# A change to a kernel

A Trainium2 kernel in raw Bass. Each change is traced through the code before it is run; then its result is given, and at the end why.

## The inputs

From the reference program:

~~~python
D_MODEL = 1024
BATCH = 1
SEQ = 512
DEPTH = 1
D_MIX = D_MODEL
A_HEADS = 8
A_HEAD_DIM = 64
A_WIDTH = A_HEADS * A_HEAD_DIM
IDX_HEADS = 8
IDX_DIM = 32
TOPK_MAX = 256
B_HEADS = 8
B_NOPE_DIM = 64
B_ROPE_DIM = 32
B_V_DIM = 64
B_WIDTH = B_HEADS * B_V_DIM
Q_LORA = 256
KV_LORA = 128
ROPE_THETA = 10000.0
Q_BLOCK = 128
DEEPNORM_ALPHA = (2 * DEPTH) ** 0.25
DEEPNORM_BETA = (8 * DEPTH) ** -0.25
LN_EPS = 1e-5
RMS_EPS = 1e-6
IN_SPLITS = (A_WIDTH, A_WIDTH, A_WIDTH, A_WIDTH, IDX_HEADS * IDX_DIM, IDX_DIM, IDX_HEADS,
             Q_LORA, KV_LORA, B_ROPE_DIM, B_WIDTH)
D_IN = sum(IN_SPLITS)
kernel_name = "hymba_dsa_mla_deepnorm_layer"
_drawn_inputs = setup_inputs
def setup_inputs(seed: int = 0) -> dict:
    key = jax.random.key(seed)
    ks = jax.random.split(key, 10)
    x = jax.random.normal(ks[0], (BATCH, SEQ, D_MODEL), jnp.float32)
    positions = jnp.broadcast_to(jnp.arange(SEQ, dtype=jnp.int32), (BATCH, SEQ))
    col_scale = jnp.concatenate([
        jnp.ones((2 * A_WIDTH,), jnp.float32),
        jnp.full((A_WIDTH,), DEEPNORM_BETA, jnp.float32),
        jnp.ones((D_IN - 3 * A_WIDTH,), jnp.float32)])
    w_in = jax.random.normal(ks[1], (DEPTH, D_MODEL, D_IN), jnp.float32) * (D_MODEL ** -0.5) * col_scale
    q_norm_g = 1.0 + 0.01 * jax.random.normal(ks[2], (DEPTH, Q_LORA), jnp.float32)
    w_uq = jax.random.normal(ks[3], (DEPTH, Q_LORA, B_HEADS * (B_NOPE_DIM + B_ROPE_DIM)), jnp.float32) * (Q_LORA ** -0.5)
    kv_norm_g = 1.0 + 0.01 * jax.random.normal(ks[4], (DEPTH, KV_LORA), jnp.float32)
    ukv_scale = jnp.concatenate([jnp.ones((B_NOPE_DIM,), jnp.float32),
                                 jnp.full((B_V_DIM,), DEEPNORM_BETA, jnp.float32)])
    w_ukv = (jax.random.normal(ks[5], (DEPTH, KV_LORA, B_HEADS, B_NOPE_DIM + B_V_DIM), jnp.float32)
             * (KV_LORA ** -0.5) * ukv_scale).reshape(DEPTH, KV_LORA, B_HEADS * (B_NOPE_DIM + B_V_DIM))
    w_out = jax.random.normal(ks[6], (DEPTH, D_MIX, D_MODEL), jnp.float32) * (D_MIX ** -0.5) * DEEPNORM_BETA
    ln_g = 1.0 + 0.01 * jax.random.normal(ks[7], (DEPTH, D_MODEL), jnp.float32)
    ln_b = 0.01 * jax.random.normal(ks[8], (DEPTH, D_MODEL), jnp.float32)
    return {"x": x, "positions": positions, "w_in": w_in, "q_norm_g": q_norm_g,
            "w_uq": w_uq, "kv_norm_g": kv_norm_g, "w_ukv": w_ukv, "w_out": w_out,
            "ln_g": ln_g, "ln_b": ln_b}
def setup_inputs(seed=0):
    import zlib
    import numpy as np
    out = dict(_drawn_inputs(seed))
    spreads = {}
    factors = {'q_norm_g': 8.0, 'w_uq': 3.33, 'kv_norm_g': 8.0, 'ln_g': 5.73, 'ln_b': 5.982}
    for name, (base, spread) in spreads.items():
        noise = np.random.default_rng([zlib.crc32(name.encode()), seed]).standard_normal(out[name].shape)
        drawn = base * np.exp(spread * noise) if base else spread * noise
        out[name] = __import__('jax').numpy.asarray(drawn.astype(out[name].dtype))
    for name, factor in factors.items():
        out[name] = (out[name] * factor).astype(out[name].dtype)
    return out
~~~

## The kernel

This version passes the check below. Parts that the changes do not touch are left out, as marked.

~~~python
import numpy as np
import concourse.bass as bass
from concourse import mybir
from contextlib import ExitStack
P = 128
SEQ, D_MODEL = 512, 1024
TT = SEQ // P
KT = D_MODEL // P
A_HEADS, A_DIM = 8, 64
A_WIDTH = A_HEADS * A_DIM
IDX_HEADS, IDX_DIM = 8, 32
TOP_K = min(256, SEQ // 4)
B_HEADS, NOPE, ROPE_D, V_DIM = 8, 64, 32, 64
# ... lines 14 to 18 left out
BANK = 512
FREQ_A, FREQ_B = A_DIM // 2, ROPE_D // 2
# ... lines 21 to 23 left out
def build(nc, x, xT, positions, freqs, w_in, q_norm_g, w_uq, kv_norm_g, w_ukv, w_out, ln_g, ln_b, out):
    f32, f32r, i32 = mybir.dt.float32, mybir.dt.float32r, mybir.dt.int32
    ACT, ALU = mybir.ActivationFunctionType, mybir.AluOpType
    c0 = 4 * A_WIDTH
    N_IDX = IDX_HEADS * IDX_DIM + IDX_DIM + IDX_HEADS
    N_LAT = Q_LORA + KV_LORA + ROPE_D
    GROUPS = [(c0, N_IDX), (c0 + N_IDX, N_LAT), (0, BANK), (A_WIDTH, BANK), (2 * A_WIDTH, BANK),
              (3 * A_WIDTH, BANK), (c0 + N_IDX + N_LAT, BANK)]
    G_IDX, G_LAT, G_Q, G_K, G_V, G_GA, G_GB = range(7)
# ... lines 33 to 37 left out
    LOADS = [(w_in_v[:, 2 * q:2 * q + 2, c:c + n], n) for c, n in GROUPS for q in range(KT // 2)]
    C_UQN = 2 * len(LOADS)
    LOADS.append((w_uq_v[:, :, 0:B_HEADS * NOPE], B_HEADS * NOPE))
    C_UQP = 2 * len(LOADS)
    LOADS.append((w_uq_v[:, :, B_HEADS * NOPE:B_HEADS * B_QK], B_HEADS * ROPE_D))
    C_UKN = 2 * len(LOADS)
    C_UKV = C_UKN + 1
    LOADS.append((w_ukv_v, BANK))
    C_OUT = 2 * len(LOADS)
    LOADS += [(w_out_v[:, k], BANK) for k in range(KT)]
# ... lines 48 to 50 left out
    def width(c):
        return LOADS[c // 2][1]
    ORDER = [3, 2, 1, 0]
    HEADS = A_HEADS
# ... lines 55 to 60 stand in the diff
        return v, m, h, (m + 1) * P
    O_AFTER = [NU_A + HEADS * (i + 1) + OT_AT - T_LAG for i in range(TT - 1)] + [NU]
    slots = []
    for u in range(NU + 1):
        if u < NU:
            slots.append(u)
        for i in range(TT):
            for b in range(2):
                if u == O_AFTER[i] + b * (i < TT - 1):
                    slots.append((i, b))
    OUT_AT = [NU_A + HEADS * (i + 1) + OT_AT + 2 for i in range(TT)]
# ... lines 72 to 77 stand in the diff
    x_hi = sb("x_hi", 0, [P, KT, SEQ], f32r)
    x_lo = sb("x_lo", 16, [P, KT, SEQ], f32r)
    qbT = sb("qbT", 0, [B_QK, B_HEADS, SEQ])
    kaT_swap = sb("kaT_swap", 178, [P, A_HEADS, SEQ], f32r)
    wo_lo_a = sb("wo_lo_a", 178, [P, KT // 2, 2, BANK], f32r)
    w_hi = sb("w_hi", 32, [P, RING, BANK], f32r)
    w_lo = sb("w_lo", 48, [P, RING, BANK], f32r)
    wo_hi = sb("wo_hi", 32, [P, KT, 2, BANK], f32r)
    w_raw = sb("w_raw", 64, [P, RING, BANK])
    qpe_tok = sb("qpe_tok", 76, [P, TT, B_HEADS * ROPE_D])
    x_res = sb("x_res", 64, [P, 2, D_MODEL])
    lng = sb("lng", 72, [P, D_MODEL])
    lnb = sb("lnb", 76, [P, D_MODEL])
    iqT = sb("iqT", 80, [P, IDX_HEADS, SEQ - P], f32r)
    ikT = sb("ikT", 92, [P, SEQ], f32r)
    latT_hi = sb("latT_hi", 80, [P, QL_T + 1, SEQ], f32r)
# ... lines 94 to 99 stand in the diff
    x_raw = sb("x_raw", 98, [P, KT, SEQ])
    iq_st = sb("iq_st", 98, [P, TT - 1, IDX_HEADS, 4, IDX_DIM])
    ik_st = sb("ik_st", 110, [P, TT, 4, IDX_DIM])
    kaT = sb("kaT", 98, [P, A_HEADS, SEQ], f32r)
    wo_lo_b = sb("wo_lo_b", 98, [P, KT // 2, 2, BANK], f32r)
    q_tok = sb("q_tok", 114, [P, TT, A_WIDTH])
    k_tok = sb("k_tok", 122, [P, TT, A_WIDTH])
    kbT = sb("kbT", 114, [B_QK, B_HEADS, SEQ])
    relu = sb("relu", 130, [P, 4, BANK])
    q_tmp = sb("q_tmp", 130, [P, 2, BANK])
    vb = sb("vb", 130, [P, TT, B_HEADS * V_DIM])
    idx_tok = sb("idx_tok", 138, [P, TT, N_IDX])
    lat_tok = sb("lat_tok", 143, [P, TT, N_LAT])
    gate = sb("gate", 138, [P, TT, D_MODEL])
# ... lines 114 to 131 stand in the diff
        return y_last if i == TT - 1 else y
    SCORE_AT = {1: 0, 2: 2 * P, 3: 5 * P}
    at = 0
    def col(n):
# ... lines 136 to 142 left out
    neg_max, row_sum, rinv = col(8), col(NU), col(HEADS)
    stats, aggr, rstd = col(24), col(3), col(1)
    minus_half, unused = col(2 * TT), col(1)
    with ExitStack() as ctx:
        ps = ctx.enter_context(nc.psum_tensor("ps", [P, 8, BANK], f32))
        acc, side = ps[:, 0:4], ps[:, 4:8]
        ps_o, ps_y, ps_s, ps_pT = ps[:, 0:2], ps[:, 2:4], ps[:, 4:6], ps[:, 6:8]
        def sem(name):
            return ctx.enter_context(nc.semaphore(name))
        x_loaded = [sem(f"x_loaded{i}") for i in range(5)]
        w_loaded = [sem(f"w_loaded{i}") for i in range(RPAIR)]
        pos_loaded, norm_g_loaded, ln_loaded = sem("pos_loaded"), sem("norm_g_loaded"), sem("ln_loaded")
        xres_loaded = [sem(f"xres_loaded{i}") for i in range(2)]
        kaT_swapped, kpe_copied, stored = sem("kaT_swapped"), sem("kpe_copied"), sem("stored")
        const_ready = sem("const_ready")
        x_hi_ready, x_lo_ready = sem("x_hi_ready"), sem("x_lo_ready")
        w_hi_ready, w_lo_ready = sem("w_hi_ready"), sem("w_lo_ready")
        warm_ready = sem("warm_ready")
        wo_hi_ready = sem("wo_hi_ready")
        wo_lo_ready = sem("wo_lo_ready")
        chunk_used = sem("chunk_used")
        acc_ready = sem("acc_ready")
        side_ready = sem("side_ready")
        acc_read = [sem(f"acc_read{i}") for i in range(4)]
        side_read = [sem(f"side_read{i}") for i in range(4)]
        trig_arg_ready, trig_ready = sem("trig_arg_ready"), sem("trig_ready")
        idx_split = sem("idx_split")
        relu_used = sem("relu_used")
        lat_ms_ready, lat_rs_ready = sem("lat_ms_ready"), sem("lat_rs_ready")
        lat_normed, lat_hi_ready = sem("lat_normed"), sem("lat_hi_ready")
        kpe_rotated, qpe_rotated = sem("kpe_rotated"), sem("qpe_rotated")
        q_step, q_rotated = sem("q_step"), sem("q_rotated")
        k_rotated = sem("k_rotated")
        a_hi_ready = sem("a_hi_ready")
        bias_ready = sem("bias_ready")
# ... lines 178 to 183 stand in the diff
        var_ready, rstd_ready = sem("var_ready"), sem("rstd_ready")
        dve_step = sem("dve_step")
        block = ctx.enter_context(nc.Block())
        F_IQ, F_IK = 0, 2 * (TT - 1)
        F_LOGIT = F_IK + 1
        F_LAT = F_LOGIT + (TT - 1) * IDX_HEADS
        F_QT = F_LAT + QL_T + 1
# ... lines 191 to 196 left out
        A_END = A_VB + TT
        A_QPET, A_KPET = A_END + 2, A_END + 6
        def seen(n):
            return 2 * (n // 4)
        def last_seen(fills, bank):
            return seen([n for n in fills if n % 4 == bank][-1]) + 2
        ACC_LAST = [last_seen([*range(A_END), A_QPET, A_QPET + 1, A_KPET], b) for b in range(4)]
        SIDE_LAST = [last_seen(range(F_END), b) for b in range(4)]
        def wait_chunk_used(eng, c):
            g, k = divmod(c, KT)
            if k < KT - 1:
                eng.wait_ge(chunk_used, (KT - 1) * g + k + 1)
            else:
                eng.wait_ge(acc_ready, TT * (g + 1))
        def wait_tok(eng, g, m):
            eng.wait_ge(acc_read[m], 2 * (g + 1))
# ... lines 213 to 218 stand in the diff
            else:
                eng.wait_ge(w_hi_ready, C_OUT + j - RING + 1)
        @block.sync
        def _(sp):
            def load(q):
                if q >= RPAIR and 2 * q < C_OUT + RING:
                    sp.wait_ge(w_lo_ready, 2 * (q - RPAIR) + 2)
                elif q >= RPAIR:
                    sp.wait_ge(w_lo_ready, C_OUT + q - RPAIR - C_OUT // 2 + 1)
                    sp.wait_ge(wo_lo_ready, q - RPAIR - C_OUT // 2 + 1)
                src, n = LOADS[q]
                s = 2 * (q % RPAIR)
                sp.dma_start(w_raw[:, s:s + 2, 0:n], src).then_inc(w_loaded[q % RPAIR], 16)
            xT_v = xT.rearrange("(k p) t -> p k t", p=P)
            for q, (a, b) in enumerate(((0, 1), (1, 2), (2, 4), (4, 6), (6, 8))):
# ... lines 234 to 243 left out
            for n in range(F_KT, F_END):
                sp.wait_ge(side_read[n % 4], seen(n) + 2)
                h = 2 * (n - F_KT)
                for a in range(2):
                    sp.dma_start(kaT_swap[A_DIM * a:A_DIM * (a + 1), h:h + 2, :].bitcast(f32),
                                 kaT[A_DIM * (1 - a):A_DIM * (2 - a), h:h + 2, :].bitcast(f32)).then_inc(kaT_swapped, 16)
# ... lines 250 to 252 left out
            sp.wait_ge(acc_read[2], ACC_LAST[2])
            sp.dma_start(kbT[NOPE:B_QK, 1:B_HEADS, :],
                         kbT[NOPE:B_QK, 0:1, :].broadcast_to([ROPE_D, B_HEADS - 1, SEQ])).then_inc(kpe_copied, 16)
# ... lines 256 to 259 left out
            sp.dma_start(lng[:, :], ln_g.broadcast_to([P, D_MODEL])).then_inc(ln_loaded, 16)
            sp.dma_start(lnb[:, :], ln_b.broadcast_to([P, D_MODEL])).then_inc(ln_loaded, 16)
# ... lines 262 to 273 left out
        def _(pool):
# ... lines 275 to 283 left out
            def rotate_queries(m):
# ... lines 285 to 288 left out
                src, t1, t2 = (v.rearrange("p (h a f) -> p h a f", a=2, f=FREQ_A)
# ... lines 290 to 293 left out
                for a in range(2):
                    pool.tensor_tensor(t1[:, :, a], src[:, :, a], cos, ALU.mult).then_inc(q_step, 1)
                    pool.tensor_tensor(t2[:, :, a], src[:, :, 1 - a], sin, ALU.mult).then_inc(q_step, 1)
                pool.wait_ge(q_step, 4 * (m + 1))
                pool.tensor_tensor(src[:, :, 0], t1[:, :, 0], t2[:, :, 0], ALU.subtract).then_inc(q_rotated, 1)
                pool.tensor_tensor(src[:, :, 1], t1[:, :, 1], t2[:, :, 1], ALU.add).then_inc(q_rotated, 1)
            for c in range(C_OUT):
# ... lines 301 to 303 left out
                pool.tensor_tensor(w_lo[:, s, 0:n], w_raw[:, s, 0:n], w_hi[:, s, 0:n], ALU.subtract).then_inc(w_lo_ready, 1)
# ... lines 305 to 308 left out
                if c in Q_ROTATE_AT:
                    rotate_queries(Q_ROTATE_AT.index(c))
            for m in range(TT):
# ... lines 312 to 316 left out
                n = B_HEADS * ROPE_D
                src, t1, t2 = (v.rearrange("p (h a f) -> p h a f", a=2, f=FREQ_B)
                               for v in (qpe_tok[:, m, :], tmp[:, 0, 0:n], tmp[:, 1, 0:n]))
                cos, sin = (trig[:, j, m, FREQ_A:NFREQ].unsqueeze(1).broadcast_to([P, B_HEADS, FREQ_B]) for j in (1, 0))
                for a in range(2):
                    pool.tensor_tensor(t1[:, :, a], src[:, :, a], cos, ALU.mult).then_inc(q_step, 1)
                    pool.tensor_tensor(t2[:, :, a], src[:, :, 1 - a], sin, ALU.mult).then_inc(q_step, 1)
# ... lines 324 to 329 stand in the diff
                wait_wo_hi(pool, c - C_OUT)
                if k == 0:
                    pool.wait_ge(scores_ready, NU_A)
                pool.tensor_tensor(wo_lo(k, 0), w_raw[:, c % RING, :], wo_hi[:, k, 0], ALU.subtract).then_inc(w_lo_ready, 1)
# ... lines 334 to 337 left out
        def _(act):
            act.dma_start(w_raw[:, 0:2, 0:N_IDX], LOADS[0][0]).then_inc(w_loaded[0], 16)
            def split_hi(c):
                n, s = width(c), c % RING
                act.wait_ge(w_loaded[(c // 2) % RPAIR], 16 * (c // 2 // RPAIR + 1))
                if c >= C_OUT:
                    k, half = divmod(c - C_OUT, 2)
                    dst = wo_hi[:, k, half]
                else:
                    dst = w_hi[:, s, 0:n]
                    if c >= RING:
                        wait_chunk_used(act, c - RING)
                act.activation(dst, w_raw[:, s, 0:n], ACT.Copy).then_inc(w_hi_ready, 1)
            def evac_group(g):
                dst = {G_IDX: idx_tok, G_LAT: lat_tok, G_Q: q_tok, G_K: k_tok, G_V: va}.get(g, gate)
                off = A_WIDTH if g == G_GB else 0
                n = GROUPS[g][1]
                if g == G_GA:
# ... lines 356 to 358 left out
                for m in range(TT):
                    act.wait_ge(acc_ready, TT * g + m + 1)
                    act.activation(dst[:, m, off:off + n], acc[:, m, 0:n],
                                   ACT.Silu if g in (G_GA, G_GB) else ACT.Copy).then_inc(acc_read[m], 2)
            for k in range(KT):
                act.wait_ge(x_loaded[k if k < 2 else 1 + k // 2], 16)
                act.activation(x_hi[:, k, :], x_raw[:, k, :], ACT.Copy).then_inc(x_hi_ready, 1)
                split_hi(k)
            def evac_idxT(n):
                act.wait_ge(side_ready, n + 1)
                if n < F_IK:
                    m, quad = divmod(n, 2)
                    dst = iqT[:, 4 * quad:4 * quad + 4, m * P:(m + 1) * P]
                else:
                    dst = ikT[:, :].rearrange("p (a b) -> p a b", a=4)
                act.activation(dst, side[:, n % 4].rearrange("p (a b) -> p a b", a=4), ACT.Copy).then_inc(side_read[n % 4], 2)
            def relu_unit(i):
                n, N = F_LOGIT + i, (2 + i // IDX_HEADS) * P
# ... lines 377 to 379 left out
                act.activation(relu[:, i % 4, 0:N], side[:, n % 4, 0:N], ACT.Relu, scale=IDX_DIM ** -0.5).then_inc(side_read[n % 4], 2)
# ... lines 381 to 387 left out
            def high_parts(first, i):
                dst, n = (qaT if first == F_QT else kaT), first + i
                act.wait_ge(side_ready, n + 1)
                for a in range(2):
                    rows = slice(A_DIM * a, A_DIM * (a + 1))
                    act.activation(dst[rows, 2 * i + a, :], side[rows, n % 4], ACT.Copy).then_inc(a_hi_ready, 1)
# ... lines 394 to 430 left out
            for m in range(TT):
                act.wait_ge(acc_ready, A_QPE + m + 1)
                act.activation(qpe_tok[:, m, :], acc[:, m, 0:B_HEADS * ROPE_D], ACT.Copy).then_inc(acc_read[m], 2)
            act.wait_ge(const_ready, 5)
            act.activation(unused, minus_half[:, 0:1], ACT.Exp)
            def evac_qpeT(j):
                quad, r = divmod(j, 2)
                act.wait_ge(acc_ready, A_END + quad + 1)
                ins = act.activation(qbT[NOPE:B_QK, 4 * quad + r, :], ps_y[32 * r:32 * r + 32, quad], ACT.Copy)
                if r == 1:
                    ins.then_inc(acc_read[2 + quad], 1)
            def exp_unit(u):
                N = unit(u)[3]
                act.wait_ge(masked_ready, u + 1)
                act.activation(probs[:, u % NPROBS, 0:N], probs[:, u % NPROBS, 0:N], ACT.Exp, bias=neg_max[:, u % 8:u % 8 + 1],
                               scale=-1.0, accum_out=row_sum[:, u:u + 1]).then_inc(probs_ready, 1)
            for first, dst in ((A_QN, qbT), (A_KN, kbT)):
                for p in range(4):
                    act.wait_ge(acc_ready, first + p + 1)
                    act.activation(dst[0:NOPE, 2 * p, :], acc[0:NOPE, p], ACT.Copy).then_inc(acc_read[p], 1)
# ... lines 451 to 453 left out
            for m in range(TT):
                act.wait_ge(acc_ready, A_VB + m + 1)
                act.activation(vb[:, m, :], acc[:, m], ACT.Copy).then_inc(acc_read[m], 2)
            def copy_probsT(u):
                N = unit(u)[3]
# ... lines 459 to 478 stand in the diff
                    evac_qpeT(u - PET_AT - 1)
                if u == PET_AT + 7:
                    act.wait_ge(acc_ready, A_END + 3)
# ... lines 482 to 489 stand in the diff
            def step(ins):
                ins.then_inc(dve_step, 1)
                count[0] += 1
                return count[0]
            def after(ins):
                dve.wait_ge(dve_step, step(ins))
            V = nc.vector
            def x_low(k):
                dve.wait_ge(x_loaded[k if k < 2 else 1 + k // 2], 16)
                dve.wait_ge(x_hi_ready, k + 1)
                V.tensor_tensor(x_lo[:, k, :], x_raw[:, k, :], x_hi[:, k, :], ALU.subtract).then_inc(x_lo_ready, 1)
# ... lines 501 to 510 left out
            after(V.tensor_copy(pos_f, pos_i[:, :]))
            for half in range(2):
                dst = ang[:, half * nt:(half + 1) * nt].rearrange("p (t f) -> p t f", t=TT)
                last = step(V.tensor_tensor(dst, pos_f.unsqueeze(2).broadcast_to([P, TT, NFREQ]),
                                            freq_sb[:, :].unsqueeze(1).broadcast_to([P, TT, NFREQ]), ALU.mult))
            dve.wait_ge(dve_step, last)
            for half in range(2):
                s = slice(half * nt, (half + 1) * nt)
                last = step(V.tensor_scalar(turns[:, s], ang[:, s], float(1 / two_pi), 0.25 * half, ALU.mult, ALU.add))
# ... lines 520 to 529 left out
            def rope(dst, src, m, heads, half, f0, wait=None):
# ... lines 531 to 551 left out
            for m in range(TT):
# ... lines 553 to 566 left out
                V.tensor_tensor(kst[:, 2:4].bitcast(f32r), k3, kst[:, 0:2], ALU.subtract).then_inc(idx_split, 1)
            dve.wait_ge(idx_split, TT)
            for m in range(TT):
                wait_tok(dve, G_LAT, m)
                for j, (a, b) in enumerate(((0, Q_LORA), (Q_LORA, Q_LORA + KV_LORA))):
                    src = lat_tok[:, m, a:b]
# ... lines 573 to 581 left out
            for m in range(TT):
                for j, (a, b) in enumerate(((0, Q_LORA), (Q_LORA, Q_LORA + KV_LORA))):
                    last = V.tensor_scalar(lat_tok[:, m, a:b], lat_tok[:, m, a:b], lat_r[:, 2 * m + j:2 * m + j + 1],
                                           None, ALU.mult).then_inc(lat_normed, 1)
# ... lines 586 to 589 left out
            for i in range((TT - 1) * IDX_HEADS):
                m, h = 1 + i // IDX_HEADS, i % IDX_HEADS
                N = (m + 1) * P
# ... lines 593 to 597 left out
                V.scalar_tensor_tensor(out=sc, in0=relu[:, i % 4, 0:N], scalar=iw[:, m * IDX_HEADS + h:m * IDX_HEADS + h + 1],
                                       in1=causal[:, SEQ - N:SEQ] if h == 0 else sc, op0=ALU.mult,
                                       op1=ALU.add).then_inc(relu_used, 1)
# ... lines 601 to 611 left out
            V.tensor_scalar(score[:, :], score[:, :], TAKEN, NEG, ALU.not_equal, ALU.mult).then_inc(bias_ready, 1)
            for t in range(QL_T + 1):
                n = F_LAT + t
                dve.wait_ge(lat_hi_ready, t + 1)
                V.scalar_tensor_tensor(out=latT_lo[:, t, :], in0=side[:, n % 4], scalar=gq[:, t:t + 1] if t < QL_T else gkv,
                                       in1=latT_hi[:, t, :], op0=ALU.mult, op1=ALU.subtract).then_inc(side_read[n % 4], 2)
# ... lines 618 to 621 left out
            for first, dst in ((F_QT, qaT), (F_KT, kaT)):
                for h in range(A_HEADS):
                    n, a = first + h // 2, h % 2
                    rows, low = slice(A_DIM * a, A_DIM * (a + 1)), slice(A_DIM * (1 - a), A_DIM * (2 - a))
                    dve.wait_ge(a_hi_ready, 2 * (n - F_QT) + a + 1)
                    ins = V.tensor_tensor(dst[low, h, :], side[rows, n % 4], dst[rows, h, :], ALU.subtract)
                    if a == 1:
                        ins.then_inc(side_read[n % 4], 2)
            def evac_qpeT(j):
# ... lines 631 to 633 left out
                if r == 1:
                    ins.then_inc(acc_read[2 + quad], 1)
            def mask_unit(u):
                v, m, h, N = unit(u)
                a = v < TT
                bias = spans[m - 1] if a and m > 0 else causal[:, SEQ - N:SEQ]
                scale = (A_DIM if a else B_QK) ** -0.5
                dve.wait_ge(scores_ready, u + 1)
                if u == 0:
                    dve.wait_ge(bias_ready, 1)
                if u >= NPROBS:
                    dve.wait_ge(transposed, slot_of[u - NPROBS] + 1)
                V.tensor_tensor_reduce(out=probs[:, u % NPROBS, 0:N], in0=ps_s[:, u % 2, 0:N], in1=bias, scale=-scale,
                                       scalar=3.0e38, op0=ALU.add, op1=ALU.min,
                                       accum_out=neg_max[:, u % 8:u % 8 + 1]).then_inc(masked_ready, 1)
            for first, dst in ((A_QN, qbT), (A_KN, kbT)):
                for p in range(4):
                    dve.wait_ge(acc_ready, first + p + 1)
                    V.tensor_copy(dst[0:NOPE, 2 * p + 1, :], acc[NOPE:P, p]).then_inc(acc_read[p], 1)
# ... lines 653 to 655 left out
            def normalise(v):
                dve.wait_ge(pv_done, HEADS * (v + 1))
                after(V.reciprocal(rinv, row_sum[:, HEADS * v:HEADS * (v + 1)]))
                V.tensor_tensor(o_norm[:, :].rearrange("p (h d) -> p h d", h=HEADS),
                                ps_o[:, v % 2].rearrange("p (h d) -> p h d", h=HEADS),
                                rinv.unsqueeze(2).broadcast_to([P, HEADS, A_DIM]), ALU.mult).then_inc(o_ps_read, 1)
            def apply_gate(v):
# ... lines 663 to 675 stand in the diff
                if j == 0:
                    dve.wait_ge(acc_ready, A_END)
                V.tensor_copy(wo_hi[:, j // 2, j % 2], w_raw[:, c % RING, :]).then_inc(wo_hi_ready, 1)
            def wo_low(k):
# ... lines 680 to 682 left out
                if k == 0:
                    dve.wait_ge(scores_ready, NU_A)
                V.tensor_tensor(wo_lo(k, 1), w_raw[:, c % RING, :], wo_hi[:, k, 1], ALU.subtract).then_inc(wo_lo_ready, 1)
            def ln_residual(i, b):
                cols, v = PIECES[i][b], y_of(i)
                src = out_ps(i, b)
# ... lines 689 to 693 left out
                V.scalar_tensor_tensor(out=v[:, cols], in0=x_res[:, i % 2, cols], scalar=ALPHA, in1=src,
                                       op0=ALU.mult, op1=ALU.add).then_inc(out_ps_read, 1)
                dve.wait_ge(out_ps_read, 2 * i + b + 1)
                n = BANK if i < TT - 1 else BANK // 2
                for a in range(cols.start // n, cols.stop // n):
                    step(V.bn_stats(stats[:, 6 * a:6 * a + 6], v[:, a * n:(a + 1) * n]))
            def ln_stats(i):
                dve.wait_ge(dve_step, count[0])
                after(V.bn_aggr(aggr[:, 0:2], stats[:, 0:12 if i < TT - 1 else 24]))
                V.tensor_scalar(aggr[:, 2:3], aggr[:, 1:2], LN_EPS, None, ALU.add).then_inc(var_ready, 1)
            def ln_centre(i, b):
# ... lines 705 to 707 left out
                step(V.scalar_tensor_tensor(out=v[:, cols], in0=v[:, cols], scalar=aggr[:, 0:1], in1=lng[:, cols],
                                            op0=ALU.subtract, op1=ALU.mult))
            def ln_scale(i, b):
# ... lines 711 to 713 left out
                V.scalar_tensor_tensor(out=v[:, cols], in0=v[:, cols], scalar=rstd, in1=lnb[:, cols],
                                       op0=ALU.mult, op1=ALU.add).then_inc(y_ready, 1)
# ... lines 716 to 718 left out
                        (u + 9, lambda: ln_centre(t, 0)), (u + 10, lambda: ln_centre(t, 1)),
                        (u + 10, lambda: ln_scale(t, 0)), (u + 11, lambda: ln_scale(t, 1))]
            for u in range(NU):
                if u >= 2:
# ... lines 723 to 732 stand in the diff
                    wo_high(u - WO_EARLY)
                if 0 <= u - NU_A < 4:
# ... lines 735 to 742 stand in the diff
                            take()
# ... lines 744 to 753 stand in the diff
                    ln_residual(t, b)
                ln_stats(t)
                for b in pieces:
                    ln_centre(t, b)
# ... lines 758 to 760 left out
        def _(pe):
            mm = nc.tensor.matmul
            def products(dst, pairs, start, stop):
                for j, (a, b) in enumerate(pairs):
                    ins = mm(dst, a, b, start=start and j == 0, stop=stop and j == len(pairs) - 1)
                return ins
            def group(g, beside=None):
                n = GROUPS[g][1]
                for k in range(KT):
                    c = KT * g + k
                    s = c % RING
                    if c == 0:
                        pe.wait_ge(x_hi_ready, 1)
                        pe.wait_ge(w_hi_ready, 1)
                        for j, (xp, wp) in enumerate(((x_hi, w_hi), (x_lo, w_hi), (x_hi, w_lo))):
                            if j > 0:
                                pe.wait_ge((x_lo_ready, w_lo_ready)[j - 1], 1)
                            for m in range(TT):
                                ins = mm(acc[:, m, 0:n], xp[:, 0, m * P:(m + 1) * P], wp[:, 0, 0:n], start=j == 0, stop=False)
# ... lines 780 to 786 left out
                    for m in range(TT):
                        if k == 0 and g > 0:
                            pe.wait_ge(acc_read[m], 2 * g)
# ... lines 790 to 803 left out
            def idx_transposes(n):
# ... lines 805 to 807 left out
                bank = fill(n)
                for j in range(4):
                    if n < F_IK:
                        m, quad = divmod(n, 2)
                        src = iq_st[:, m, 4 * quad + j].rearrange("p a d -> p (a d)")
                    else:
                        src = ik_st[:, j].rearrange("p a d -> p (a d)")
                    ins = nc.tensor.transpose(bank[:, j * P:(j + 1) * P], src, ident[:, :])
                ins.then_inc(side_ready, 1)
            def idx_logits(i):
                m, h = 1 + i // IDX_HEADS, i % IDX_HEADS
                N = (m + 1) * P
                bank = fill(F_LOGIT + i)
# ... lines 821 to 823 left out
                mm(bank[:, 0:N], iqT[:, h, (m - 1) * P:m * P], ikT[:, 0:N], start=True, stop=True).then_inc(side_ready, 1)
            def lat_transposes():
                pe.wait_ge(lat_normed, 2 * TT)
                for t in range(QL_T + 1):
                    bank = fill(F_LAT + t)
# ... lines 829 to 831 left out
            def a_transposes(first, i):
                src, bank = (q_tok if first == F_QT else k_tok), fill(first + i)
# ... lines 834 to 867 left out
            for m in range(TT):
                pe.wait_ge(acc_read[m], seen(A_QPE + m))
# ... lines 870 to 875 left out
            for p in range(4):
                pe.wait_ge(acc_read[p], seen(A_QN + p))
# ... lines 878 to 882 left out
            def scores(u):
                v, m, h, N = unit(u)
# ... lines 885 to 887 left out
                else:
                    pe.wait_ge(masked_ready, u - 1)
# ... lines 890 to 898 left out
                else:
                    if u == NU_A:
                        for p in range(4):
                            pe.wait_ge(acc_read[p], ACC_LAST[p])
                        pe.wait_ge(kpe_copied, 16)
                    ins = mm(ps_s[:, b, 0:N], qbT[:, h, t], kbT[:, h, 0:N], start=True, stop=True)
                ins.then_inc(scores_ready, 1)
# ... lines 906 to 908 left out
            for p in range(4):
                pe.wait_ge(acc_read[p], seen(A_KN + p))
                s, cols = C_UKN % RING, slice(p * P, (p + 1) * P)
                products(acc[:, p], ((w_hi[:, s, cols], latT_hi[:, QL_T, :]), (w_hi[:, s, cols], latT_lo[:, QL_T, :]),
                                     (w_lo[:, s, cols], latT_hi[:, QL_T, :])), True, True).then_inc(acc_ready, 1)
            def qpe_transposes():
                pe.wait_ge(qpe_rotated, 2 * TT)
                for quad in range(2):
                    pe.wait_ge(acc_read[2 + quad], seen(A_QPET + quad))
# ... lines 918 to 920 left out
            def kpe_transposes():
                pe.wait_ge(kpe_rotated, TT)
                pe.wait_ge(acc_read[2], seen(A_KPET))
# ... lines 924 to 926 left out
            for m in range(TT):
                pe.wait_ge(acc_read[m], seen(A_VB + m))
                s, t0 = C_UKV % RING, slice(m * P, (m + 1) * P)
                products(acc[:, m], ((latT_hi[:, QL_T, t0], w_hi[:, s, :]), (latT_hi[:, QL_T, t0], w_lo[:, s, :]),
                                     (latT_lo[:, QL_T, t0], w_hi[:, s, :])), True, True).then_inc(acc_ready, 1)
# ... lines 932 to 942 stand in the diff
                bank = slot(slot_of[u])
                pe.wait_ge(probs_ready, u + 1)
                for j in range(m + 1):
                    ins = nc.tensor.transpose(bank[:, j * P:(j + 1) * P], probs[:, u % NPROBS, j * P:(j + 1) * P], ident[:, :])
# ... lines 947 to 970 stand in the diff
            def out_products(i, a, z):
                last = i == TT - 1
                for n in range(a, z):
                    b, r = divmod(n, 3 * KT)
                    k, j = divmod(r, 3)
                    cols = PIECES[i][b]
                    half, wcols = cols.start // BANK, slice(cols.start % BANK, cols.start % BANK + cols.stop - cols.start)
                    if b == 0 and j == 0 and k in (0, KT // 2):
                        pe.wait_ge(oT_hi_ready, 2 * i + 1 + (k > 0))
                        pe.wait_ge(oT_lo_ready, 2 * i + 1 + (k > 0))
# ... lines 981 to 983 left out
                            pe.wait_ge(wo_lo_ready, KT)
                    if r == 0:
                        if last:
# ... lines 987 to 993 stand in the diff
                            pe.wait_ge(out_ps_read, 2 * i - 1 + b)
                    o, w = ((0, wo_hi[:, k, half]), (0, wo_lo(k, half)), (1, wo_hi[:, k, half]))[j]
                    ins = mm(out_ps(i, b), oT[i % 2][:, o, k, :], w[:, wcols], start=(r == 0), stop=(r == 3 * KT - 1))
                    if r == 3 * KT - 1:
                        ins.then_inc(out_ps_ready, 1)
            oT = (oT0, oT1)
            NSTEP = 6 * KT
            per = NSTEP // HEADS
            for u in range(NU + PV_LAG):
                if 2 <= u < NU:
                    scores(u)
                if 0 <= u - T_LAG < NU:
                    transposes(u - T_LAG)
                if u - PV_LAG >= 0:
                    outputs(u - PV_LAG)
# ... lines 1009 to 1012 left out
                i, j = divmod(u - NU_A, HEADS)
                if 0 < i < TT and OT_AT <= j < OT_AT + 2:
                    o_transposes(i - 1, j - OT_AT)
                for t in range(TT - 1):
                    if 0 <= u - OUT_AT[t] < HEADS:
                        out_products(t, per * (u - OUT_AT[t]), per * (u - OUT_AT[t] + 1))
            done = per * (NU + PV_LAG - OUT_AT[TT - 2])
            out_products(TT - 2, done, NSTEP - LAST_STEPS)
            for b in range(2):
                o_transposes(TT - 1, b)
            out_products(TT - 2, NSTEP - LAST_STEPS, NSTEP)
            out_products(TT - 1, 0, 3 * KT * len(PIECES[TT - 1]))
# ... lines 1025 to 1031 stand in the diff
WO_EARLY, WO_LATE = 12, 36
Q_ROTATE_AT = [28, 33, 38, 43]
def kernel(**inputs):
    import concourse.bacc as bacc
# ... lines 1036 to 1038 left out
    uq = a["w_uq"][0].reshape(Q_LORA, B_HEADS, B_QK)
    ukv = a["w_ukv"][0].reshape(KV_LORA, B_HEADS, NOPE + V_DIM)
    def parts(w, n):
        return np.concatenate([w[:, :, :n].reshape(w.shape[0], -1), w[:, :, n:].reshape(w.shape[0], -1)], axis=1)
    freqs = np.concatenate([np.float32(10000.0) ** (-np.arange(0, d, 2, dtype=np.float32) / np.float32(d))
                            for d in (A_DIM, ROPE_D)]).astype(np.float32)
# ... lines 1045 to 1065 left out
~~~

## The check

Each version is built for the chip and then run in the instruction-level simulator with its race detector on. The run must end, and the outputs must be finite and agree with the reference within bounds. A version can fail by a data race, a semaphore race, a deadlock, NaN or inf, wrong values, a read of memory that it has not written, or a refusal by the build. The simulator fills memory that was never written with NaN and refuses most reads of bytes that still belong to an earlier tile. The race detector takes semaphore waits and drains, with what follows from them, as order. Queue order serves between TensorE's matmuls and transposes, except in the row-tile case below; on another engine it does not order a compute instruction's write after an earlier compute instruction's read, whatever the distance. It also counts as data races, when nothing orders them, two engines on one PSUM bank and 32-partition quadrant, reads included; two matmuls from different row tiles of one tiling mode into one bank and quadrant; and two Pool instructions in which different Q7 cores both read or both write the same 16 partitions, the cores being counted from each operand's start partition. A wait on an engine's compute instruction covers its earlier compute instructions. Most reads of SBUF or PSUM bytes last written under another tensor's name are refused, padding included.

## Change 1, to the kernel above

~~~diff
--- before.py
+++ after.py
@@ -55,6 +55,7 @@
     NU_A = TT * HEADS
     NU = 2 * NU_A
     NPASS = 2 * TT
+    NPAIR = TT * B_HEADS // 2
     def unit(u):
         v, h = divmod(u, HEADS)
         m = ORDER[v % TT]
@@ -72,6 +73,9 @@
     PIECES = [[slice(0, BANK), slice(BANK, D_MODEL)]] * (TT - 1) + [[slice(0, BANK), slice(BANK, BANK + BANK // 2),
                                                                     slice(BANK + BANK // 2, D_MODEL)]]
     slot_of = {x: n for n, x in enumerate(slots)}
+    VB_ORDER = [0, 1, 3, 2]
+    PAIR_AT = {NU_A + 2 * g + 2 + PV_LAG: g for g in range(NPAIR) if NU_A + 2 * g + 2 + PV_LAG < NU}
+    PAIRS_LATE = NPAIR - len(PAIR_AT)
     base = -(-nc.sbuf_base // 64) * 64
     def sb(name, kib, shape, dt=f32):
         return nc.alloc_sbuf_tensor_at(name, shape, dt, offset=base + int(kib * 1024))
@@ -94,6 +98,7 @@
     latT_lo = sb("latT_lo", 86, [P, QL_T + 1, SEQ], f32r)
     oT0 = sb("oT0", 80, [P, 2, KT, P], f32r)
     o_norm = sb("o_norm", 92, [P, A_WIDTH])
+    obT = sb("obT", 92, [P, B_HEADS // 2, P])
     tmp = sb("tmp", 94, [P, 2, BANK])
     y = sb("y", 94, [P, D_MODEL])
     y_last = sb("y_last", 0, [P, D_MODEL])
@@ -114,18 +119,22 @@
     warm = sb("warm", 154, [P, P])
     va = sb("va", 154, [P, TT, A_WIDTH])
     qaT = sb("qaT", 162, [P, A_HEADS, SEQ], f32r)
-    oT1 = sb("oT1", 162, [P, 2, KT, P], f32r)
+    oT1 = sb("oT1", 24, [P, 2, KT, P], f32r)
+    probsT_b = sb("probsT_b", 162, [P, 3, 2, BANK], f32r)
+    vb_parts = [sb(f"vb_parts{j}", kib, [P, B_HEADS // 2, 4, V_DIM], f32r) for j, kib in enumerate((174, 196, 130, 88))]
     probs = sb("probs", 16, [P, NPROBS, BANK])
     trig_tmp = sb("trig_tmp", 178, [P, 2, 2 * TT * NFREQ])
     probsT = sb("probsT", 26, [P, 3, BANK])
     causal = sb("causal", 194, [P, SEQ])
     score = sb("score", 196, [P, (2 + 3 + 4) * P])
+    half_sum = sb("half_sum", 200, [P, 2, 2, P])
     trig = sb("trig", 200.5, [P, 2, TT, NFREQ])
     ident = sb("ident", 202, [P, P])
     kpe_tok = sb("kpe_tok", 202.5, [P, TT, ROPE_D])
     small = sb("small", 203, [P, 256])
     pos_i = sb("pos_i", 204, [P, TT], i32)
     freq_sb = sb("freq_sb", 204.25, [P, NFREQ])
+    crossed = sb("crossed", 204.5, [P, 2, P])
     def wo_lo(k, half):
         return (wo_lo_a if k < KT // 2 else wo_lo_b)[:, k % (KT // 2), half]
     def y_of(i):
@@ -178,6 +187,10 @@
         scores_ready, masked_ready, probs_ready = sem("scores_ready"), sem("masked_ready"), sem("probs_ready")
         transposed, probsT_copied = sem("transposed"), sem("probsT_copied")
         pv_done = sem("pv_done")
+        probsT_lo_ready = sem("probsT_lo_ready")
+        vb_hi_ready, vb_lo_dve, vb_lo_pool = sem("vb_hi_ready"), sem("vb_lo_dve"), sem("vb_lo_pool")
+        pair_read, pair_crossed, pair_merged = sem("pair_read"), sem("pair_crossed"), sem("pair_merged")
+        gate_scaled, obT_ready = sem("gate_scaled"), sem("obT_ready")
         o_ps_read, o_ready = sem("o_ps_read"), sem("o_ready")
         oT_hi_ready, oT_lo_ready = sem("oT_hi_ready"), sem("oT_lo_ready")
         out_ps_ready, out_ps_read, y_ready = sem("out_ps_ready"), sem("out_ps_read"), sem("y_ready")
@@ -213,6 +226,8 @@
         def out_ps(i, b):
             bank = (ps_s[:, 0], ps_s[:, 1], ps_o[:, 0])[b] if i == TT - 1 else ps_y[:, b]
             return bank[:, 0:PIECES[i][b].stop - PIECES[i][b].start]
+        def pair_done(g):
+            return NU_A + 2 * (g + 1)
         def wait_wo_hi(eng, j):
             if j < RING:
                 eng.wait_ge(wo_hi_ready, j + 1)
@@ -324,6 +339,10 @@
                 pool.wait_ge(q_step, 4 * (TT + m + 1))
                 pool.tensor_tensor(src[:, :, 0], t1[:, :, 0], t2[:, :, 0], ALU.subtract).then_inc(qpe_rotated, 1)
                 pool.tensor_tensor(src[:, :, 1], t1[:, :, 1], t2[:, :, 1], ALU.add).then_inc(qpe_rotated, 1)
+            for n, j in enumerate((3, 2)):
+                pool.wait_ge(vb_hi_ready, VB_ORDER.index(j) + 1)
+                pool.tensor_tensor(vb_parts[j][:, :, 1:3], vb[:, j, :].rearrange("p (q a d) -> p q a d", a=2, d=V_DIM),
+                                   vb_parts[j][:, :, 0:4:3], ALU.subtract).then_inc(vb_lo_pool, 1)
             for k in range(KT):
                 c = C_OUT + 2 * k
                 pool.wait_ge(w_loaded[(c // 2) % RPAIR], 16 * (c // 2 // RPAIR + 1))
@@ -459,20 +478,45 @@
                 act.wait_ge(transposed, slot_of[u] + 1)
                 if u >= 3:
                     act.wait_ge(pv_done, u - 2)
-                act.activation(probsT[:, u % 3, 0:N], ps_pT[:, slot_of[u] % 2, 0:N], ACT.Copy).then_inc(probsT_copied, 1)
+                dst = probsT[:, u % 3, 0:N] if u < NU_A else probsT_b[:, u % 3, 0, 0:N]
+                act.activation(dst, ps_pT[:, slot_of[u] % 2, 0:N], ACT.Copy).then_inc(probsT_copied, 1)
             def copy_oT_hi(i, b):
                 n = slot_of[i, b]
                 if i >= 2 and b == 0:
                     act.wait_ge(out_ps_ready, 2 * (i - 1))
-                act.wait_ge(transposed, n + 1)
-                act.activation((oT0, oT1)[i % 2][:, 0, 4 * b:4 * b + 4, :],
-                               ps_pT[:, n % 2].rearrange("p (a b) -> p a b", a=4), ACT.Copy).then_inc(oT_hi_ready, 1)
+                if b == 0:
+                    act.wait_ge(transposed, n + 1)
+                    src = ps_pT[:, n % 2].rearrange("p (a b) -> p a b", a=4)
+                else:
+                    act.wait_ge(obT_ready, i + 1)
+                    src = obT[:, :, :]
+                act.activation((oT0, oT1)[i % 2][:, 0, 4 * b:4 * b + 4, :], src, ACT.Copy).then_inc(oT_hi_ready, 1)
+            def vb_high(n):
+                j = VB_ORDER[n]
+                if n == 0:
+                    act.wait_ge(scores_ready, NU_A)
+                    act.wait_ge(masked_ready, NU_A)
+                if j == 2:
+                    act.wait_ge(vb_lo_dve, 2)
+                act.activation(vb_parts[j][:, :, 0:4:3], vb[:, j, :].rearrange("p (q a d) -> p q a d", a=2, d=V_DIM),
+                               ACT.Copy).then_inc(vb_hi_ready, 1)
+            def cross_pair(g):
+                act.wait_ge(pair_read, g + 1)
+                if g >= 2:
+                    act.wait_ge(pair_merged, 2 * (g - 1))
+                act.activation(crossed[0:V_DIM, g % 2], half_sum[V_DIM:P, g % 2, 0], ACT.Copy).then_inc(pair_crossed, 1)
+                act.activation(crossed[V_DIM:P, g % 2], half_sum[0:V_DIM, g % 2, 1], ACT.Copy).then_inc(pair_crossed, 1)
             for u in range(NU + T_LAG):
                 if u >= T_LAG:
                     copy_probsT(u - T_LAG)
                 i, j = divmod(u - NU_A, HEADS)
-                if 0 < i < TT and OT_AT <= j < OT_AT + 2:
-                    copy_oT_hi(i - 1, j - OT_AT)
+                if 0 < i < TT and j == OT_AT:
+                    copy_oT_hi(i - 1, 0)
+                if 0 < i < TT and j == OT_AT + 2:
+                    copy_oT_hi(i - 1, 1)
+                g = PAIR_AT.get(u - 1)
+                if g is not None:
+                    cross_pair(g)
                 if 2 <= u < NU:
                     exp_unit(u)
                 if 0 <= u - PET_AT - 1 < 4:
@@ -482,8 +526,15 @@
                     act.activation(kbT[NOPE:B_QK, 0, :], ps_y[0:ROPE_D, 0], ACT.Copy).then_inc(acc_read[2], 2)
                 if 0 <= u - WO_LATE < RING:
                     split_hi(C_OUT + RING + u - WO_LATE)
-            for b in range(2):
-                copy_oT_hi(TT - 1, b)
+                if u == NU_A:
+                    for n in range(TT - 1):
+                        vb_high(n)
+                if u == NU_A + 1:
+                    vb_high(TT - 1)
+            copy_oT_hi(TT - 1, 0)
+            for g in range(NPAIR - PAIRS_LATE, NPAIR):
+                cross_pair(g)
+            copy_oT_hi(TT - 1, 1)
         @block.vector
         def _(dve):
             count = [0]
@@ -663,13 +714,51 @@
                 m = ORDER[v % TT]
                 cols = slice(A_WIDTH * (v // TT), A_WIDTH * (v // TT + 1))
                 dve.wait_ge(o_ps_read, v + 1)
-                wait_tok(dve, G_GB if v >= TT else G_GA, m)
+                wait_tok(dve, G_GA, m)
                 V.tensor_tensor(gate[:, m, cols], o_norm[:, :], gate[:, m, cols], ALU.mult).then_inc(o_ready, 1)
             def copy_oT_lo(i, b):
                 dst = (oT0, oT1)[i % 2]
                 dve.wait_ge(oT_hi_ready, 2 * i + b + 1)
-                V.tensor_tensor(dst[:, 1, 4 * b:4 * b + 4, :], ps_pT[:, slot_of[i, b] % 2].rearrange("p (a b) -> p a b", a=4),
-                                dst[:, 0, 4 * b:4 * b + 4, :], ALU.subtract).then_inc(oT_lo_ready, 1)
+                src = ps_pT[:, slot_of[i, b] % 2].rearrange("p (a b) -> p a b", a=4) if b == 0 else obT[:, :, :]
+                V.tensor_tensor(dst[:, 1, 4 * b:4 * b + 4, :], src, dst[:, 0, 4 * b:4 * b + 4, :],
+                                ALU.subtract).then_inc(oT_lo_ready, 1)
+            def probs_low(u):
+                N, w = unit(u)[3], u % 3
+                dve.wait_ge(probsT_copied, u + 1)
+                V.tensor_tensor(probsT_b[:, w, 1, 0:N], ps_pT[:, slot_of[u] % 2, 0:N], probsT_b[:, w, 0, 0:N],
+                                ALU.subtract).then_inc(probsT_lo_ready, 1)
+            def vb_low(n):
+                j = VB_ORDER[n]
+                dve.wait_ge(vb_hi_ready, n + 1)
+                V.tensor_tensor(vb_parts[j][:, :, 1:3], vb[:, j, :].rearrange("p (q a d) -> p q a d", a=2, d=V_DIM),
+                                vb_parts[j][:, :, 0:4:3], ALU.subtract).then_inc(vb_lo_dve, 1)
+            def read_pair(g):
+                dve.wait_ge(pv_done, pair_done(g))
+                bank = ps_o[:, g % 2].rearrange("p (h a t) -> p h t a", h=2, a=2)
+                if g >= 2:
+                    dve.wait_ge(pair_merged, 2 * (g - 1))
+                V.tensor_reduce(half_sum[:, g % 2], bank, mybir.AxisListType.X, ALU.add).then_inc(pair_read, 1)
+            def merge_pair(g):
+                dve.wait_ge(pair_crossed, 2 * (g + 1))
+                if g % 4 == 0 and g > 0:
+                    dve.wait_ge(oT_lo_ready, 2 * (g // 4))
+                for a in range(2):
+                    rows = slice(V_DIM * a, V_DIM * (a + 1))
+                    V.tensor_tensor(obT[rows, g % 4], half_sum[rows, g % 2, a], crossed[rows, g % 2],
+                                    ALU.add).then_inc(pair_merged, 1)
+            def scale_gate(v):
+                m = ORDER[v % TT]
+                dve.wait_ge(probs_ready, HEADS * (v + 1))
+                after(V.reciprocal(rinv, row_sum[:, HEADS * v:HEADS * (v + 1)]))
+                wait_tok(dve, G_GB, m)
+                g3 = gate[:, m, A_WIDTH:].rearrange("p (h d) -> p h d", h=HEADS)
+                V.tensor_tensor(g3, g3, rinv.unsqueeze(2).broadcast_to([P, HEADS, V_DIM]), ALU.mult).then_inc(gate_scaled, 1)
+            def gate_obT(i):
+                n = slot_of[i, 1]
+                dve.wait_ge(transposed, n + 1)
+                dve.wait_ge(pair_merged, 8 * (i + 1))
+                V.tensor_tensor(obT[:, :, :], obT[:, :, :], ps_pT[:, n % 2].rearrange("p (a b) -> p a b", a=4),
+                                ALU.mult).then_inc(obT_ready, 1)
             def wo_high(j):
                 c = C_OUT + j
                 dve.wait_ge(w_loaded[(c // 2) % RPAIR], 16 * (c // 2 // RPAIR + 1))
@@ -723,10 +812,16 @@
                     mask_unit(u)
                 v, j = divmod(u, HEADS)
                 i = v - TT
-                if v > 0 and j == PV_LAG:
+                if 0 < v <= TT and j == PV_LAG:
                     normalise(v - 1)
-                if v > 0 and j == (PV_LAG + 1 if v <= TT else PV_LAG):
+                if 0 < v <= TT and j == PV_LAG + 1:
                     apply_gate(v - 1)
+                if v > TT and j == 2:
+                    scale_gate(v - 1)
+                if u - T_LAG >= NU_A:
+                    probs_low(u - T_LAG)
+                if NU_A < u <= NU_A + 2:
+                    vb_low(u - NU_A - 1)
                 if 0 <= u - PET_AT - 1 < 4:
                     evac_qpeT(u - PET_AT - 1)
                 if 0 <= u - WO_EARLY < RING:
@@ -735,8 +830,16 @@
                     wo_low(u - NU_A)
                 if 0 <= u - WO_LATE - 3 < RING and (u - WO_LATE - 3) % 2 == 0:
                     wo_low(4 + (u - WO_LATE - 3) // 2)
-                if 0 < i and OT_AT <= j < OT_AT + 2:
-                    copy_oT_lo(i - 1, j - OT_AT)
+                if 0 < i and j == OT_AT:
+                    copy_oT_lo(i - 1, 0)
+                if 0 < i and j == OT_AT + 1:
+                    gate_obT(i - 1)
+                if 0 < i and j == OT_AT + 2:
+                    copy_oT_lo(i - 1, 1)
+                if u in PAIR_AT:
+                    read_pair(PAIR_AT[u])
+                if u - 1 in PAIR_AT:
+                    merge_pair(PAIR_AT[u - 1])
                 for t in range(TT - 2):
                     for at_u, take in ln_schedule(t):
                         if at_u == u:
@@ -744,10 +847,15 @@
             for at_u, take in ln_schedule(TT - 3):
                 if at_u >= NU:
                     take()
-            normalise(NPASS - 1)
-            apply_gate(NPASS - 1)
-            for b in range(2):
-                copy_oT_lo(TT - 1, b)
+            for u in range(NU, NU + T_LAG):
+                probs_low(u - T_LAG)
+            scale_gate(NPASS - 1)
+            copy_oT_lo(TT - 1, 0)
+            for g in range(NPAIR - PAIRS_LATE, NPAIR):
+                read_pair(g)
+                merge_pair(g)
+            gate_obT(TT - 1)
+            copy_oT_lo(TT - 1, 1)
             for t in range(TT - 2, TT):
                 pieces = range(len(PIECES[t]))
                 for b in pieces:
@@ -932,11 +1040,13 @@
             def slot(n):
                 if n < 2:
                     pe.wait_ge(side_read[2 + n], SIDE_LAST[2 + n])
-                elif isinstance(slots[n - 2], int):
+                elif not isinstance(slots[n - 2], int):
+                    i, b = slots[n - 2]
+                    pe.wait_ge(*((oT_lo_ready, 2 * i + 1), (obT_ready, i + 1))[b])
+                elif slots[n - 2] < NU_A:
                     pe.wait_ge(probsT_copied, slots[n - 2] + 1)
                 else:
-                    i, b = slots[n - 2]
-                    pe.wait_ge(oT_lo_ready, 2 * i + b + 1)
+                    pe.wait_ge(probsT_lo_ready, slots[n - 2] - NU_A + 1)
                 return ps_pT[:, n % 2]
             def transposes(u):
                 v, m, h, N = unit(u)
@@ -947,24 +1057,43 @@
                 ins.then_inc(transposed, 1)
             def outputs(u):
                 v, m, h, N = unit(u)
-                if h == 0:
-                    if v < 2:
-                        pe.wait_ge(acc_read[v], ACC_LAST[v])
+                if v < TT:
+                    if h == 0:
+                        if v < 2:
+                            pe.wait_ge(acc_read[v], ACC_LAST[v])
+                        else:
+                            pe.wait_ge(o_ps_read, v - 1)
+                        if v == 0:
+                            for t in range(TT):
+                                wait_tok(pe, G_V, t)
+                    pe.wait_ge(probsT_copied, u + 1)
+                    for j in range(m + 1):
+                        ins = mm(ps_o[:, v % 2, h * A_DIM:(h + 1) * A_DIM], probsT[:, u % 3, j * P:(j + 1) * P],
+                                 va[:, j, h * A_DIM:(h + 1) * A_DIM], start=(j == 0), stop=(j == m))
+                    ins.then_inc(pv_done, 1)
+                    return
+                g, a = divmod(u - NU_A, 2)
+                if a == 0:
+                    if g < 2:
+                        pe.wait_ge(o_ps_read, TT - 1 + g)
                     else:
-                        pe.wait_ge(o_ps_read, v - 1)
-                    if v == 0:
-                        for t in range(TT):
-                            wait_tok(pe, G_V, t)
-                pe.wait_ge(probsT_copied, u + 1)
-                vals = va if v < TT else vb
+                        pe.wait_ge(pair_read, g - 1)
+                    if g == 0:
+                        pe.wait_ge(vb_lo_dve, 2)
+                        pe.wait_ge(vb_lo_pool, 2)
+                pe.wait_ge(probsT_lo_ready, u - NU_A + 1)
                 for j in range(m + 1):
-                    ins = mm(ps_o[:, v % 2, h * A_DIM:(h + 1) * A_DIM], probsT[:, u % 3, j * P:(j + 1) * P],
-                             vals[:, j, h * A_DIM:(h + 1) * A_DIM], start=(j == 0), stop=(j == m))
+                    ins = mm(ps_o[:, g % 2, 2 * P * a:2 * P * (a + 1)],
+                             vb_parts[j][:, h // 2, 2 * a:2 * a + 2].rearrange("p a d -> p (a d)"),
+                             probsT_b[:, u % 3, :, j * P:(j + 1) * P], start=(j == 0), stop=(j == m))
                 ins.then_inc(pv_done, 1)
             def o_transposes(i, b):
                 m = ORDER[i]
                 bank = slot(slot_of[i, b])
-                pe.wait_ge(o_ready, TT + i + 1)
+                if b == 0:
+                    pe.wait_ge(o_ready, i + 1)
+                else:
+                    pe.wait_ge(gate_scaled, i + 1)
                 for j in range(4):
                     ins = nc.tensor.transpose(bank[:, j * P:(j + 1) * P], gate[:, m, (4 * b + j) * P:(4 * b + j + 1) * P], ident[:, :])
                 ins.then_inc(transposed, 1)
@@ -987,7 +1116,7 @@
                             if b < 2:
                                 pe.wait_ge(masked_ready, NU)
                             else:
-                                pe.wait_ge(o_ps_read, NPASS - 1)
+                                pe.wait_ge(pair_read, NPAIR - 1)
                         elif i == 0:
                             pe.wait_ge(acc_read[2 + b], ACC_LAST[2 + b])
                         else:
@@ -1025,7 +1154,7 @@
 LAST_STEPS = 6
 NWARM = 9
 T_LAG, PV_LAG = 2, 4
-NPROBS = 5
+NPROBS = 4
 OT_AT = 5
 QT_AT, KT_AT = 4, 4
 PET_AT = 8
~~~

### Trace

1. The diff, hunk by hunk.
 - NPAIR = 4·8/2 = 16.
 - VB_ORDER, PAIR_AT and PAIRS_LATE set up the pair schedule.
 - SBUF: obT at 92; oT1 moves from 162 to 24; probsT_b at 162; four vb_parts at 174, 196, 130 and 88; half_sum at 200; crossed at 204.5.
 - New semaphores, and `pair_done`.
 - Pool makes the low parts of vb blocks 3 and 2.
 - ACT: `copy_probsT` target, `copy_oT_hi` from obT for b = 1, `vb_high`, `cross_pair`, a new tail.
 - DVE: `probs_low`, `vb_low`, `read_pair`, `merge_pair`, `scale_gate`, `gate_obT`, new placements, a new tail.
 - PE: `slot` waits, B-half `outputs` on ps_o, `o_transposes` waits, the last `out_products` wait.
 - NPROBS goes from 5 to 4.

2. Sizes and overlaps, in KiB. probs 16..24 and oT1 24..32. Does oT1 overwrite live probsT (26..32)? Its first write is `copy_oT_hi(1, 0)`, which waits `transposed` on a PE instruction issued after every A-half `outputs`. A wait on an engine's compute instruction covers its earlier compute instructions, so the old reads are covered. probsT_b 162..174 and vb_parts[0] 174..178 lie on qaT; `act.wait_ge(scores_ready, NU_A)` closes that for ACT, and DVE follows through `vb_hi_ready`.

3. vb_parts[2] at 130..134 covers vb[:, 0] and vb[:, 1]. `if j == 2: act.wait_ge(vb_lo_dve, 2)` orders it after DVE's reads of blocks 0 and 1. DVE's second `vb_low` had itself waited `vb_hi_ready` 2, so ACT's own earlier reads are ordered too. Pool's write into that block waits `vb_hi_ready` 4. vb_parts[1] at 196..200 lies on score; `masked_ready` NU_A covers its last reader. vb_parts[3] at 88..92 lies on latT_lo, whose PE products precede the scores waited on.

4. half_sum 200..202 covers the end of score and trig. The first `read_pair` waits `pv_done` 34, which PE reaches only after `vb_lo_pool` 2, behind Pool's rotations. DVE's own earlier reads come back through its masks, which PE's work follows. obT 92..94 lies on o_norm: last read in `apply_gate(3)` at u = 37, first obT write in `merge_pair(0)` at u = 39. That write waits `pair_crossed` 2, and ACT's crossing waits `pair_read` 1, a later DVE instruction. Ordered. crossed ends at 205.5 KiB = 210432 bytes above base. Against 208 KiB = 212992 bytes usable that leaves 2560 bytes if base adds only the carveout; the exact base is not printed.

5. Arithmetic of a pair. Slots 0 and 3 of vb_parts are the high parts of the even and odd head, slots 1 and 2 the low parts. For a = 0 the stationary slice is `2 * a:2 * a + 2` = (hi, lo), for a = 1 (lo, hi). The moving [P, 2, 128] gives 256 columns, high and low probabilities. `"p (h a t) -> p h t a"` sums those two. `crossed[0:V_DIM]` takes rows 64..127 of head 0, `crossed[V_DIM:P]` rows 0..63 of head 1; the merge puts the even head on rows 0..63 and the odd on 64..127. That matches the transposed gate. Normalisation goes into the gate in `scale_gate`. Two heads share one ps_o bank, but the first group is finished when the second starts; as the Trainium skill's PSUM page states, a first matmul clears written-bits, not data.

6. Middle trip, pass i = 0, p = 45. Slots run 43, (0,0), 44, (0,1), 45, 46. PE at 46 issues `o_transposes(0, 1)`, waiting `oT_lo_ready` 1 from DVE at u = 45 and `gate_scaled` 1 from u = 42. `gate_obT(0)` at DVE u = 46 needs `pair_merged` 8: pair 3 is read at u = 44 and merged at u = 45. ACT's `copy_oT_hi(0, 1)` at u = 47 waits `obT_ready` 1. Unit 46's slot also waits it, at PE u = 48. The steady state runs. With NPROBS = 4, `mask_unit(u)` waits for the transpose of u−4, which PE issues at u−2; no stall.

7. Bank reuse of ps_o at the start: g = 0 waits `o_ps_read` 3 (v = 2, bank 0), g = 1 waits 4 (v = 3, bank 1); DVE supplies the fourth at u = 36, PE needs it at u = 38. Good. For g ≥ 2, `pe.wait_ge(pair_read, g - 1)` requires pairs 0..g−2.

8. Last trips. PAIR_AT keys are 38 + 2g while below 64: g = 12 gives 62, g = 13 gives 64 and is excluded. The loop therefore reads 13 pairs, `pair_read` ends at 13, and PAIRS_LATE = 3. Does PE need a late pair before its loop ends? Unit 60 is g = 14, a = 0: it waits `pair_read` 13, satisfied. Unit 62 is g = 15, a = 0, issued at PE u = 66: it waits `pair_read` 14, so it needs `read_pair(13)`.

9. Where does DVE issue `read_pair(13)`? After its loop come the remaining steps of `ln_schedule(TT - 3)`, `probs_low(62)`, `probs_low(63)`, `scale_gate(7)`, then `copy_oT_lo(TT - 1, 0)`, and only then `for g in range(NPAIR - PAIRS_LATE, NPAIR)`. `copy_oT_lo(3, 0)` waits `oT_hi_ready` 2·3 + 0 + 1 = 7. Passes 0..2 give six; the seventh is ACT's `copy_oT_hi(3, 0)`, which waits `transposed` slot_of[3, 0] + 1.

10. Can that count be met otherwise? O_AFTER[3] = NU = 64, so (3, 0) and (3, 1) are the last two entries of `slots`. One increment per slot means every slot up to and including (3, 0) must have been transposed. In PE's loop `0 < i < TT` excludes i = 4, so `o_transposes(3, 0)` stands only in the tail, after the loop that contains `outputs(62)`. `read_pair` is the printed place that increments `pair_read`. PE waits for DVE, DVE for ACT, ACT for PE: a closed ring on every schedule.

11. Remaining places, briefly. `out_products(3)` with b = 2 waits `pair_read` 15, covering g = 14 in bank 0, but is never reached. `gate_obT` takes one PSUM and one SBUF input; `merge_pair` starts both SBUF inputs on the same partition; both are legal. `probs_low` waits `probsT_copied`, so ACT and DVE do not read one ps_pT bank at once. Whether the builder accepts a 3-D moving operand against a 2-D output is not settled by the printed lines.

12. Weighing: no data race or unwritten read was found before the tail. The ring in steps 8 to 10 is certain: PE stops in `outputs(62)` on `pair_read` 14, DVE in `copy_oT_lo(3, 0)` on `oT_hi_ready` 7, ACT in `copy_oT_hi(3, 0)` on `transposed`. A build refusal is only possible. The forecast is a deadlock.

Verdict before the run: it deadlocks (chance of passing: 3 in 100).

### Result

The version deadlocked.

~~~text
DeadlockException: Deadlock detected!
simulate(): machine quiescent with 9 timeline(s) still parked — deadlock:
  Core 0: ACT waits for DVE, DVE waits for ACT.
  Core 0: ACT is stuck at I-1133 (Activation, kernel.py:501): vb_lo_dve (Sem159) is 1 and must be >= 2. DVE I-2078 (TensorTensor, kernel.py:733) would add 1, but comes 1 instruction after I-2076, where DVE is stuck.
  Core 0: DVE is stuck at I-2076 (TensorTensor, kernel.py:728): probsT_copied (Sem155) is 32 and must be >= 33. ACT I-1136 (Activation, kernel.py:482) would add 1, but comes 2 instructions after I-1133, where ACT is stuck; 31 more instructions would add to it.
  Core 0: PL is stuck at I-517 (TensorTensor, kernel.py:344): vb_hi_ready (Sem158) is 3 and must be >= 4. ACT I-1133 (Activation, kernel.py:501) would add 1, but ACT is stuck at it.
  Core 0: SP is stuck at I-201 (EventSemaphore, just before kernel.py:246): w_lo_ready (Sem121) is 62 and must be >= 63. PL I-521 (TensorTensor, kernel.py:352) would add 1, but comes 2 instructions after I-517, where PL is stuck; 7 more instructions would add to it.
  Core 0: PE is stuck at I-3988 (EventSemaphore, just before kernel.py:1056): probsT_lo_ready (Sem157) is 0 and must be >= 1. DVE I-2076 (TensorTensor, kernel.py:728) would add 1, but DVE is stuck at it; 31 more instructions would add to it.
~~~

## Trying a fix

DVE is parked in `probs_low(32)` at u = 34, with `probsT_copied` 32 of 33. ACT would supply it in `copy_probsT(32)` at u = 34, but is parked at the end of u = 33 in `vb_high(3)`, whose j = 2 makes it wait for `vb_lo_dve` 2. The second `vb_low` stands behind `probs_low` in the same DVE trip. Change 1 set that order. Pool, SP and PE only follow. The repair must let DVE issue `vb_low(1)` first: its `vb_hi_ready` 2 is already met, since Pool's line shows 3. Delaying `vb_high` instead would delay Pool and PE too. The tails carry the same slip, found in steps 8 to 10: `copy_oT_hi(3, 0)` and `copy_oT_lo(3, 0)` stand before the late pairs on which PE's `outputs(62)` depends. Both engines need the pairs first, because `merge_pair` waits for `cross_pair`.

~~~diff
--- before.py
+++ after.py
@@ -532,7 +532,7 @@
                 if u == NU_A + 1:
                     vb_high(TT - 1)
-            copy_oT_hi(TT - 1, 0)
             for g in range(NPAIR - PAIRS_LATE, NPAIR):
                 cross_pair(g)
+            copy_oT_hi(TT - 1, 0)
             copy_oT_hi(TT - 1, 1)
         @block.vector
@@ -819,8 +819,8 @@
                 if v > TT and j == 2:
                     scale_gate(v - 1)
+                if NU_A < u <= NU_A + 2:
+                    vb_low(u - NU_A - 1)
                 if u - T_LAG >= NU_A:
                     probs_low(u - T_LAG)
-                if NU_A < u <= NU_A + 2:
-                    vb_low(u - NU_A - 1)
                 if 0 <= u - PET_AT - 1 < 4:
                     evac_qpeT(u - PET_AT - 1)
@@ -851,8 +851,8 @@
                 probs_low(u - T_LAG)
             scale_gate(NPASS - 1)
-            copy_oT_lo(TT - 1, 0)
             for g in range(NPAIR - PAIRS_LATE, NPAIR):
                 read_pair(g)
                 merge_pair(g)
+            copy_oT_lo(TT - 1, 0)
             gate_obT(TT - 1)
             copy_oT_lo(TT - 1, 1)
~~~

At u = 34 DVE now supplies `vb_lo_dve` 2 before it needs ACT's copy. In the tails pairs 13, 14 and 15 need `pv_done` 60, 62 and 64; `read_pair(13)` frees `outputs(62)`, PE then reaches `o_transposes(3, 0)`, and both moved copies follow. No count, wait or address changes. The remaining risk is a race or a value fault in the B half, which the first run never reached, and the left-out layer-norm lines. Chance of passing: 75 in 100.

The patched version passed the check.

The pass confirms that the reordered queues open both rings. Swapping `vb_low` with `probs_low` and moving the tail copies were not tried apart, and the patched version was not run on a chip. The patch cures the fault with no added wait and gives up no part of the change. The sentence "Both engines need the pairs first" is false for the deadlock. By the printed lines, moving DVE's copy alone opens the tail ring: `read_pair(13)` is issued before `merge_pair(13)` waits for ACT, PE then finishes its loop and issues `o_transposes(3, 0)`, and ACT's copy and crossings can follow in their old order. ACT's move is harmless but not needed for that. One phrase of the forecast is also false: "the B half, which the first run never reached". DVE stopped at `probs_low(32)`, a B-half unit, after `mask_unit(34)`.

## Why change 1 failed

The deciding rule is that each engine issues its own instructions in order and a wait holds what follows; the Trainium skill's PSUM page calls the ScalarE and VectorE queues strict FIFO.

Before the change neither ring existed. ACT had no wait on DVE's low parts of vb, and DVE no wait on `probsT_copied`. In the tail, the last pass waited `o_ps_read` 6, which DVE supplied in its loop, so `outputs` never needed a step that stood behind the last transposes.

The tail follows the same rule: work that PE needs to finish its loop must not be queued behind a copy of what PE produces after it.

A chip would hang too: the waits are unsatisfiable by program order, and the Trainium skill's hang-debugging page names such waits as a cause of hangs.

The trace in hindsight. The outcome was reached by a wrong cause. Steps 8 to 10 decided it with the tail ring. The run stopped long before that ring, so it was not observed, but the printed lines support it and the patched version removes it.

Step 3 met the deciding wait, `act.wait_ge(vb_lo_dve, 2)`, but used it only as order for memory and did not ask whether DVE's second `vb_low` could issue.

Step 12 is false where it names the stops: "PE stops in `outputs(62)` on `pair_read` 14, DVE in `copy_oT_lo(3, 0)` on `oT_hi_ready` 7, ACT in `copy_oT_hi(3, 0)`". All three stop earlier, at the start of the B half. Step 6's "The steady state runs" is false for this version: DVE stops at u = 34, before the trips that step 6 follows, though the waits that it lists are read rightly.

Step 11's doubt about the 3-D moving operand is settled for the build and the simulator: the patched version passed with that operand unchanged.

To carry over. When a change adds waits that can lead from one in-order engine through others back to it, list their queues around the first trip of the new phase and follow each awaited increment. It may stand behind a wait of its own engine, as long as that wait can be met without it; a chain of waits that returns to its start is a deadlock. Do this for the prologue as well as the tail.
